# A change to a kernel

A Trainium2 kernel in Tile. Each change is traced through the code before it is run; then its result is given, and at the end why.

## The inputs

From the reference program:

~~~python
D_MODEL = 1024
BATCH = 1
SEQ = 1024
DEPTH = 1
GRID_W = 64
CTX_LEN = 256
D_MIX = D_MODEL
NA_HEADS = 8
NA_HEAD_DIM = 64
NA_WIN_H = 8
NA_WIN_W = 16
NA_W = NA_HEADS * NA_HEAD_DIM
ML_HEADS = 4
ML_QK_DIM = 64
ML_V_DIM = 128
ML_QK_W = ML_HEADS * ML_QK_DIM
ML_V_W = ML_HEADS * ML_V_DIM
ML_CHUNK = 128
ML_N_GATES = 4 * ML_HEADS
CONV_K = 5
ROPE_BASE = 10000.0
N_EXPERTS = 16
CAPACITY_FACTOR = 2
D_FF = 2816
LN_EPS = 1e-5
DEEPNORM_ALPHA = (2.0 * DEPTH) ** 0.25
DEEPNORM_BETA = (8.0 * DEPTH) ** -0.25
SPLITS = (NA_W, 2 * NA_W, 3 * NA_W, 3 * NA_W + ML_QK_W, 3 * NA_W + 2 * ML_QK_W, 3 * NA_W + 2 * ML_QK_W + ML_V_W, 3 * NA_W + 2 * ML_QK_W + 2 * ML_V_W)
D_IN = 3 * NA_W + 2 * ML_QK_W + 2 * ML_V_W + ML_N_GATES
kernel_name = "hybrid_natten_mlstm_ec_moe_dit_layer"
_drawn_inputs = setup_inputs
def setup_inputs(seed: int = 0) -> dict:
    key = jax.random.key(seed)
    ks = jax.random.split(key, 20)
    f32 = jnp.float32
    D = D_MODEL
    nrm = lambda k, shape, scale: jax.random.normal(k, shape, f32) * scale
    gate_base = np.concatenate([np.zeros(ML_HEADS), np.linspace(3.0, 6.0, ML_HEADS),
                                np.zeros(ML_HEADS), np.linspace(3.0, 6.0, ML_HEADS)]).astype(np.float32)
    return {
        "x": nrm(ks[0], (BATCH, SEQ, D), 1.0),
        "c": nrm(ks[1], (BATCH, D), 1.0),
        "ctx": nrm(ks[2], (BATCH, CTX_LEN, D), 1.0),
        "c_ctx": nrm(ks[3], (D,), 1.0),
        "w_ada": nrm(ks[4], (DEPTH, D, 6 * D), 0.5 * D ** -0.5),
        "b_ada": nrm(ks[5], (DEPTH, 6 * D), 0.02),
        "w_in": nrm(ks[6], (DEPTH, D, D_IN), D ** -0.5),
        "b_gate": jnp.asarray(gate_base)[None, :] + nrm(ks[7], (DEPTH, ML_N_GATES), 0.1),
        "conv_qk": nrm(ks[8], (DEPTH, CONV_K, 2 * ML_QK_W), CONV_K ** -0.5),
        "na_rel_bias": nrm(ks[9], (DEPTH, NA_HEADS, 2 * NA_WIN_H - 1, 2 * NA_WIN_W - 1), 0.1),
        "ml_norm_g": 1.0 + nrm(ks[10], (DEPTH, ML_V_W), 0.02),
        "w_out": nrm(ks[11], (DEPTH, D_MIX, D), DEEPNORM_BETA * D_MIX ** -0.5),
        "ln1_g": 1.0 + nrm(ks[12], (DEPTH, D), 0.02),
        "ln1_b": nrm(ks[13], (DEPTH, D), 0.02),
        "w_router": nrm(ks[14], (DEPTH, D, N_EXPERTS), D ** -0.5),
        "w_expert_gate": nrm(ks[15], (DEPTH, N_EXPERTS, D, D_FF), D ** -0.5),
        "w_expert_up": nrm(ks[16], (DEPTH, N_EXPERTS, D, D_FF), D ** -0.5),
        "w_expert_down": nrm(ks[17], (DEPTH, N_EXPERTS, D_FF, D), DEEPNORM_BETA * D_FF ** -0.5),
        "ln2_g": 1.0 + nrm(ks[18], (DEPTH, D), 0.02),
        "ln2_b": nrm(ks[19], (DEPTH, D), 0.02),
    }
def setup_inputs(seed=0):
    import zlib
    import numpy as np
    out = dict(_drawn_inputs(seed))
    spreads = {}
    factors = {'ctx': 4.282,
     'b_ada': 7.351,
     'na_rel_bias': 64.0,
     'ml_norm_g': 34.573,
     'ln1_g': 2.859,
     'ln1_b': 2.734,
     'ln2_g': 8.48,
     'ln2_b': 8.259}
    for name, (base, spread) in spreads.items():
        noise = np.random.default_rng([zlib.crc32(name.encode()), seed]).standard_normal(out[name].shape)
        drawn = base * np.exp(spread * noise) if base else spread * noise
        out[name] = jnp.asarray(drawn.astype(out[name].dtype))
    for name, factor in factors.items():
        out[name] = (out[name] * factor).astype(out[name].dtype)
    return out
~~~

## The kernel

This version passes the check below. Parts that the changes do not touch are left out, as marked.

~~~python
from contextlib import ExitStack
import numpy as np
import concourse.bass as bass
import concourse.tile as tile
from concourse import mybir
F32 = mybir.dt.float32
F32R = mybir.dt.float32r
BF16 = mybir.dt.bfloat16
I32 = mybir.dt.int32
AF = mybir.ActivationFunctionType
ALU = mybir.AluOpType
AX = mybir.AxisListType
PSUM = bass.MemoryType.PSUM
DRAM = bass.MemoryType.DRAM
D = 1024
SEQ = 1024
CTX = 256
NH = 8
MH = 4
NE = 16
# ... lines 21 to 29 left out
NKEY = {(rb, cb): ROWN[rb] * COLN[cb] for rb, cb in UNITS}
KOFF = {}
_o = 0
for _u in UNITS:
# ... lines 34 to 41 stand in the diff
    COFF[_n] = _o
    _o += 8 * _w
WTOT = _o
def _half_cols(base):
    h = np.arange(MH)[:, None] * 64
    j = np.concatenate([np.arange(16), np.arange(32, 48)])
    return (base + h + j).reshape(-1), (base + h + j + 16).reshape(-1)
def _chunk_cols():
    out = {}
    for n, base in (("qm", 1536), ("km", 1792)):
        a, b = _half_cols(base)
        out[n] = np.concatenate([a, b])
    out["vm0"] = np.concatenate([np.arange(2048, 2304), np.arange(3072, 3088)])
    out["vm1"] = np.arange(2304, 2560)
    out["va0"] = np.arange(1024, 1280)
    out["va1"] = np.arange(1280, 1536)
    out["om0"] = np.arange(2560, 2816)
# ... lines 59 to 77 left out
def _tables():
# ... lines 79 to 84 left out
    rope = np.stack([np.cos(ang), np.sin(ang)], 1).astype(f)
    p = np.arange(128)
    ident = np.eye(128, dtype=f)
# ... lines 88 to 91 left out
    cst = np.concatenate([ident, tri_f, tri_b, neg_f, neg_b], 1).astype(f)
    slots = np.tile(p.astype(f)[None, :], (128, 1))
    before = (p[None, :] < p[:, None]).astype(f)
# ... lines 95 to 98 left out
def prep(inp):
    a = {k: np.asarray(v) for k, v in inp.items()}
    def kt(m):
        return np.ascontiguousarray(m.reshape(8, 128, -1).transpose(1, 0, 2))
    cols = _chunk_cols()
    w_in = a["w_in"][0]
    wp = np.concatenate([kt(w_in[:, cols[n]]).reshape(128, -1) for n, _ in CHUNKS], 1)
# ... lines 106 to 109 left out
    tab = np.concatenate([a["na_rel_bias"][0].reshape(NH, -1), np.full((NH, 1), NEG, np.float32)], 1)
    bias = tab[:, _bias_index()]
    cc = np.stack([a["c"][0], a["c_ctx"]], 1)
    b_ada = a["b_ada"][0]
    rope, cst = _tables()
    def rows(v):
        return np.ascontiguousarray(np.broadcast_to(v[None, :], (128, v.shape[0])))
    out = {
# ... lines 118 to 124 stand in the diff
        "w_in": wp, "bias": np.ascontiguousarray(bias), "rope": rope, "cst": cst, "w_out": kt(a["w_out"][0]),
        "misc": np.ascontiguousarray(np.concatenate(
            [kt(cc).reshape(128, 16), b_ada[:2048].reshape(2, 8, 128).transpose(2, 1, 0).reshape(128, 16),
             rows(a["b_gate"][0]), a["ml_norm_g"][0].reshape(4, 128).T, conv.reshape(128, 20)], 1)),
        "b_ada2": np.ascontiguousarray(b_ada[2048:].reshape(32, 128)),
        "lnv": np.ascontiguousarray(np.stack([a[n][0] for n in ("ln1_g", "ln1_b", "ln2_g", "ln2_b")])),
        "w_router": kt(a["w_router"][0]),
# ... lines 132 to 134 left out
def f32(ap):
    return ap.bitcast(F32)
class K:
    def __init__(self, nc, tc, ctx, d, o):
        self.nc, self.tc, self.ctx, self.d, self.o = nc, tc, ctx, d, o
    def pool(self, **kw):
        return self.tc.tile_pool(reuse_waits="tile", **kw)
    def consts(self):
        nc, tc, d, ctx = self.nc, self.tc, self.d, self.ctx
        self.dram = ctx.enter_context(tc.tile_pool(name="dram", bufs=1, space=DRAM))
        self.cp = cp = ctx.enter_context(tc.tile_pool(name="cp", bufs=1))
# ... lines 146 to 148 left out
        self.b_ada = misc[:, 16:32].rearrange("p (a b) -> p a b", b=2)
        self.b_gate, self.mlg = misc[:, 32:48], misc[:, 48:52]
        self.conv = misc[:, 52:72].rearrange("p (a b) -> p a b", b=5)
        self.cst = cp.tile([128, 906], F32, name="cst")
        cst = self.cst[:, 0:640].rearrange("p (a b) -> p a b", a=5)
        self.ident = cst[:, 0, :]
        self.negm = (cst[:, 3, :], cst[:, 4, :])
        self.slots, self.before, self.tid = self.cst[:, 640:768], self.cst[:, 768:896], self.cst[:, 896:906]
# ... lines 157 to 161 left out
        self.zeros = cp.tile([128, 256], F32, name="zeros")
        nc.vector.memset(self.zeros, 0.0)
# ... lines 164 to 167 left out
        dr = self.dram
        self.AQ = [dr.tile([2, 128, SEQ], F32, name=f"AQ{p}") for p in range(4)]
        self.AK = [dr.tile([2, 128, SEQ + CTX], F32, name=f"AK{p}") for p in range(4)]
# ... lines 171 to 178 stand in the diff
        self.H2 = dr.tile([SEQ, D], F32, name="H2")
        self.ACC = dr.tile([SEQ, D], F32, name="ACC")
        self.AFF = cp.tile([128, 8, NE], F32, name="AFF")
        self.MIX = dr.tile([2, D, SEQ], F32, name="MIX")
    def consts_late(self):
        self.nc.sync.dma_start(self.cst, self.d["cst"])
# ... lines 185 to 191 stand in the diff
        self.up = es.enter_context(self.pool(name="up", bufs=1))
        self.wp = es.enter_context(self.pool(name="wp", bufs=2))
        self.ev = es.enter_context(self.pool(name="ev", bufs=2))
        self.mg = es.enter_context(self.pool(name="mg", bufs=1))
        self.pa = es.enter_context(self.pool(name="pa", bufs=3, space=PSUM))
        self.pm = es.enter_context(self.pool(name="pm", bufs=1, space=PSUM))
# ... lines 198 to 206 stand in the diff
            ahead += cost
            while ahead > 0:
                next(fill)
                next(fill)
                ahead -= 2.1
        cs.close()
        with self.pool(name="mp", bufs=1) as self.mp:
            for _ in self.mlstm():
                next(fill, None)
            for _ in fill:
                pass
        es.close()
    def bank(self, tag):
        return self.pm.tile([128, 512], F32, name=f"ps_{tag}", tag=tag)
    def start(self):
        nc, d, cv, up = self.nc, self.d, self.cv, self.up
        sc = up.tile([128, 8, 2], F32, name="sc")
        nc.scalar.activation(sc, self.cc, AF.Silu)
        mod = up.tile([128, 8, 2, 2], F32, name="mod")
        nc.vector.tensor_scalar(self.b_ada[:, :, 1], self.b_ada[:, :, 1], 1.0, None, op0=ALU.add)
        self.W = {}
        for n in ("km", "qm"):
            self.W[n] = [self.wp.tile([128, 8, 272], F32R, name=x) for x in ("wH", "wL")]
        banks = {("km", 0): [self.pa.tile([128, 512], F32, name="ps_in", tag="a") for _ in range(3)],
                 ("km", 1): [self.bank(t) for t in "sn"], ("qm", 0): [self.bank(t) for t in "kx"]}
        groups = [(n, m, 512 * i, 256 if i == 2 else 512, ps) for (n, m), bs in banks.items() for i, ps in enumerate(bs)]
# ... lines 233 to 276 stand in the diff
                ms = slice(128 * m, 128 * m + 128)
# ... lines 278 to 313 stand in the diff
        width = dict(CHUNKS)
        pend = []
        todo = iter([(n, q) for n in order[1:] for q in range(4)])
        st = {}
        def load():
            n, q = next(todo, (None, 0))
            if n:
                w = width[n]
                o = COFF[n] + 2 * q * w
                t = st[n, q] = self.wp.tile([128, 2, 272], F32, name="ws", bufs=3)
                nc.gpsimd.dma_start(t[:, :, :w], d["w_in"][:, o:o + 2 * w].rearrange("p (k w) -> p k w", k=2))
        def convert(n, q):
            if q == 0:
                self.W[n] = [self.wp.tile([128, 8, 272], F32R, name=x) for x in ("wH", "wL")]
            H, L = self.W[n]
            s, w, t = slice(2 * q, 2 * q + 2), width[n], st.pop((n, q))
# ... lines 330 to 339 left out
        for _ in range(3):
            load()
        for ci, n in enumerate(order):
            nxt = order[ci + 1] if ci + 1 < len(order) else None
            if n == "qm":
                pieces = [("c", 1, t0, 512, hh) for t0 in (0, 512) for hh in range(2)]
            elif n[0] == "p":
                pieces = [("c", m, t0, 512, hh) for m in range(2) for t0 in (0, 512) for hh in range(2)]
                pieces.append(("c", 1, 1024, 256, None))
            else:
                pieces = [("t", t, 0, width[n], None) for t in range(8 if n[:2] == "om" else 10)]
            if n == "qm":
                ps = self.pa.tile([128, 512], F32, name="ps_in", tag="a")
                H, L = self.W["km"]
                for k in range(8):
                    for i, (a, b) in enumerate(((H, self.uH), (L, self.uH), (H, self.uL))):
                        nc.tensor.matmul(ps[:, :256], a[:, k, 128:256], b[:, k, SEQ:], start=(k == 0 and i == 0),
                                         stop=(k == 7 and i == 2))
                pend.append(lambda ps=ps: self.take_xp("km", 1, SEQ, CTX, ps))
                yield
# ... lines 360 to 366 stand in the diff
                H, L = self.W[n]
                ks = range(8) if hh is None else range(4 * hh, 4 * hh + 4)
                for k in ks:
                    for i in range(3):
                        if kind == "c":
                            a, b = ((H, self.uH), (L, self.uH), (H, self.uL))[i]
                            l, r = a[:, k, 128 * m:128 * m + 128], b[:, k, t0:t0 + w]
                        else:
                            a, b = ((self.uH, H), (self.uH, L), (self.uL, H))[i]
                            l, r = a[:, k, 128 * m:128 * m + 128], b[:, k, :w]
                        nc.tensor.matmul(ps[:, :w], l, r, start=(k == 0 and i == 0), stop=(k == 7 and i == 2))
                yield
                while pend:
                    pend.pop()()
                if hh in (None, 1):
                    pend.append(lambda a=(n, kind, m, t0, w, ps): self.evac(*a))
# ... lines 383 to 389 left out
    def evac(self, n, kind, m, t0, w, ps):
        nc, ev = self.nc, self.ev
        if n == "qm":
            self.take_xp(n, m, t0, w, ps)
        elif n[0] == "p":
            p = int(n[1])
            e = ev.tile([128, 2, 512], F32R, name="ev")
            if m == 0:
                src = ps.rearrange("p (r b c) -> p r b c", r=8, b=4)
                hv, lv = (e[:, i].rearrange("p (b r c) -> p r b c", r=8, b=4) for i in range(2))
                nc.scalar.copy(hv, src)
                nc.vector.tensor_sub(lv, src, f32(hv))
                dst = self.AQ[p]
            else:
                nc.scalar.copy(e[:, 0, :w], ps[:, :w])
                nc.vector.tensor_sub(e[:, 1, :w], ps[:, :w], f32(e[:, 0, :w]))
                dst = self.AK[p]
            nc.sync.dma_start(dst.rearrange("s p t -> p s t")[:, :, t0:t0 + w], f32(e[:, :, :w]))
        else:
            c = int(n[2])
            ts = slice(128 * m, 128 * m + 128)
# ... lines 411 to 418 stand in the diff
            nh = 256 // hw
            e = ev.tile([128, 2, 512], F32R, name="ev")
            v = e[:, 0].rearrange("p (h s c) -> p h s c", h=nh, s=2)
            pv = ps[:, :256].rearrange("p (h c) -> p h c", h=nh)
            nc.scalar.copy(v[:, :, 0, :], pv)
# ... lines 424 to 429 stand in the diff
                nc.sync.dma_start(self.MV[c][ts], f32(v.rearrange("p h s c -> p h (s c)")))
    def gather_vals(self, c):
        for cb in range(4):
# ... lines 433 to 435 left out
    def take_xp(self, n, m, t0, w, ps):
        nc = self.nc
        if t0 == 0:
            x = self.xp[n, m] = self.cv.tile([128, SEQ + CTX + 8], F32, name="xp", tag="xp", bufs=4)
            for a, b in ((0, 2), (SEQ + 2, SEQ + 6), (SEQ + CTX + 6, SEQ + CTX + 8)):
                nc.gpsimd.memset(x[:, a:b], 0.0)
        x = self.xp[n, m]
        off = t0 + 2 if t0 < SEQ else t0 + 6
        nc.scalar.copy(x[:, off:off + w], ps[:, :w])
# ... lines 445 to 544 stand in the diff
            v = cols(dst)
            nc.vector.tensor_copy(v[:, 0, 2:10, :], G[:, 0:8, base:base + 4])
            nc.vector.tensor_copy(v[:, 0, 0:2, :], G[:, 8:10, base:base + 4])
            nc.vector.tensor_copy(v[:, 1, 2:10, :], G[:, 7::-1, base + 8:base + 12])
            nc.vector.tensor_copy(v[:, 1, 0:2, :], G[:, 9:7:-1, base + 8:base + 12])
        nc.vector.scalar_tensor_tensor(LF, FG, -1.0, FG, op0=ALU.mult, op1=ALU.max)
        nc.scalar.activation(LF, LF, AF.Exp, scale=-1.0)
        nc.scalar.activation(LF, LF, AF.Ln, bias=1.0)
        nc.vector.scalar_tensor_tensor(LF, FG, 0.0, LF, op0=ALU.min, op1=ALU.subtract)
        yield 2.0
        lH, lL = (self.mg.tile([128, 128], F32R, name=x) for x in ("lH", "lL"))
        nc.scalar.copy(lH, LF)
        nc.vector.tensor_sub(lL, LF, f32(lH))
        yield 0.3
        yield 0.0
        pc = self.bank("s")
        for dr in range(2):
            s = slice(64 * dr, 64 * dr + 64)
            nc.tensor.matmul(pc[:, s], self.tri[dr], lH[:, s], start=True, stop=False)
# ... lines 564 to 570 stand in the diff
        nc.vector.tensor_sub(AP, IG, BC)
        yield 0.3
# ... lines 573 to 580 stand in the diff
        am = self.mg.tile([128, 1], F32, name="am")
        nc.vector.tensor_copy(am[0:64], MX[0:64, 127:128])
        nc.vector.tensor_copy(am[64:128], MX[64:128, 0:1])
        yield 0.9
        yield 0.0
# ... lines 586 to 592 stand in the diff
        nc.vector.memset(ML, 0.0)
        vi, vl, va, vb = cols(MI), cols(ML), cols(AM), cols(BL)
        for j in range(10):
            nc.vector.tensor_max(vl[:, :, j, :], vi[:, :, j, :], va[:, :, j, :])
            if j < 9:
                nc.vector.tensor_add(vi[:, :, j + 1, :], vb[:, :, j, :], vl[:, :, j, :])
# ... lines 599 to 605 stand in the diff
        nc.vector.tensor_sub(self.WT, AP, ML)
        nc.vector.tensor_sub(self.INT, MI, MT)
        nc.vector.tensor_add(self.FL, BC, MT)
# ... lines 609 to 612 left out
        yield 1.0
    def mlstm(self):
# ... lines 615 to 618 left out
        nc.vector.tensor_copy(vH[:, :, 129:130], self.zeros[:, 0:10, None])
        nc.vector.tensor_copy(vL[:, :, 128:130], self.zeros[:, 0:20].rearrange("p (a b) -> p a b", b=2))
        X = {}
# ... lines 622 to 627 left out
        def load(h, part):
            src = self.MV[h // 2][:, h % 2, :].rearrange("(t p) (s c) -> p t s c", p=128, s=2)
            def vals(ts):
# ... lines 631 to 637 stand in the diff
                rows(k[0], 0, 0)
                rows(k[0], 1, 0)
            elif part == 7:
                rows(X["k2"][1], 0, 1)
                rows(X["k2"][1], 1, 1)
                vals(slice(3, 5))
            elif part == 8:
                vals(slice(2, 6, 3))
# ... lines 646 to 652 stand in the diff
            kt = X["kt"] = mp.tile([128, 10, 64], F32, name="mkt")
            nc.gpsimd.dma_start(kt, self.KTOK[:, 64 * h:64 * h + 64].rearrange("(t p) c -> p t c", p=128))
        def weigh(h, b):
            n = 2 if b < 4 else 1
            w32 = mp.tile([128, 2, 2, 64], F32, name="kw32")
            kt = X["kt"]
            for dr in range(2):
                t = tidx(dr, 2 * b)
                src = kt[:, t:t + n] if dr == 0 else kt[:, t:t - n:-1]
                w = colr(self.WT, h)[:, dr, 2 * b:2 * b + n]
                nc.gpsimd.tensor_tensor(w32[:, dr, :n], src, w[:, :, None].to_broadcast([128, n, 64]), op=ALU.mult)
            H = mp.tile([128, 2, 2, 2, 64], F32R, name="kwH", bufs=2)
            L = mp.tile([128, 2, 2, 2, 64], F32R, name="kwL", bufs=2)
            for i in range(2):
                nc.gpsimd.tensor_copy(H[:, :, :n, i, :], w32[:, :, :n])
            for i in range(2):
                nc.gpsimd.tensor_sub(L[:, :, :n, i, :], w32[:, :, :n], f32(H[:, :, :n, i, :]))
# ... lines 670 to 682 left out
        def scores_el(h, b):
# ... lines 684 to 692 left out
            H = mp.tile([128, 4, 128], F32R, name="mpH", bufs=2)
            L = mp.tile([128, 4, 128], F32R, name="mpL", bufs=2)
# ... lines 695 to 697 left out
        def step_pe(h, j):
            if j >= 2:
                q = X["q"][0]
                H, L = X["P", (j - 2) // 2]
# ... lines 702 to 727 left out
        def step_el(h, j):
# ... lines 729 to 755 left out
            if j >= 2:
# ... lines 757 to 761 left out
                hs = X["hs"]
                for dr in range(2):
                    t = tidx(dr, j)
                    if j < 6:
                        nc.scalar.activation(hs[:, t, :], x[:, dr, 0:128], AF.Copy, scale=r[:, dr])
                    else:
                        nc.vector.scalar_tensor_tensor(hs[:, t, :], x[:, dr, 0:128], r[:, dr], hs[:, t, :],
                                                       op0=ALU.mult, op1=ALU.add)
                        nc.vector.bn_stats(X["st"][:, t, :], hs[:, t, :])
        def tail(h, hs):
            sg = mp.tile([128, 8, 128], F32, name="msg")
            nc.gpsimd.dma_start(sg, self.SG[:, 128 * h:128 * h + 128].rearrange("(t p) c -> p t c", p=128))
            st = X.pop("st")
# ... lines 775 to 777 left out
            yield
            rs = mp.tile([128, 2, 8], F32, name="mrs")
            nc.gpsimd.tensor_add(rs[:, 0], mv[:, :, 1], self.eps.to_broadcast([128, 8]))
# ... lines 781 to 788 stand in the diff
                yield
                pt = self.bank("sn"[g])
                for i in range(4):
                    nc.tensor.transpose(pt[:, 128 * i:128 * i + 128], hs[:, 4 * g + i, :], self.ident)
                e = self.ev.tile([128, 2, 512], F32R, name="ev")
                nc.scalar.copy(e[:, 0], pt)
                nc.vector.tensor_sub(e[:, 1], pt, f32(e[:, 0]))
                nc.sync.dma_start(self.MIX[:, 512 + 128 * h:640 + 128 * h, 512 * g:512 * g + 512].rearrange(
                    "s p t -> p s t"), f32(e))
        rest = iter(())
        load_kt(0)
        for i in range(6, 10):
            load(0, i)
        for _ in range(4):
            yield
        for h in range(MH):
            hs = mp.tile([128, 8, 128], F32, name="mhs", bufs=2)
# ... lines 806 to 838 left out
            rest = tail(h, hs)
            next(rest)
        for _ in rest:
            yield
            yield
    def phase_att(self):
# ... lines 845 to 850 left out
        pt = es.enter_context(self.pool(name="pt", bufs=3, space=PSUM))
# ... lines 852 to 854 left out
        heads, vals, bias = {}, {}, {}
        def load_head(h):
            p, s = divmod(h, 2)
            rows = slice(64 * s, 64 * s + 64)
# ... lines 859 to 867 left out
        def load_vals(h, rb):
            hs = slice(128 * (h % 4), 128 * (h % 4) + 128)
# ... lines 870 to 941 left out
        def st_d(n):
# ... lines 943 to 945 left out
            for j in range(2):
                P = Pt[n][j]
# ... lines 948 to 956 left out
        def st_e(n):
            h, rb, cp = seq[n]
            tls, tc_ = T.pop(n)
            H = aw.tile([128, 10, 128], F32R, name="aPH")
            L = aw.tile([128, 10, 128], F32R, name="aPL")
# ... lines 962 to 971 left out
        def st_f(n):
            h, rb, cp = seq[n]
            H, L = PT.pop(n)
# ... lines 975 to 1072 left out
    def load_rows(self, i):
# ... lines 1074 to 1076 left out
        if i == 5:
            self.wr = rp.tile([128, 8, NE], F32, name="wr")
            self.nc.sync.dma_start(self.wr, d["w_router"])
            return
        pool, name, src = ((o, "AB", d["lnv"][1:2, :]), (o, "G2", self.ADA[:, 2 * D:3 * D]),
# ... lines 1082 to 1084 left out
    def mix_rows(self):
        nc, rp = self.nc, self.rp
        tmp = rp.tile([128, D], F32, name="tmp", tag="R0")
# ... lines 1088 to 1090 left out
    def load_out(self, kk):
# ... lines 1092 to 1094 left out
        ws = self.stage.tile([128, 2, D], F32, name="wo_st", tag="st")
# ... lines 1096 to 1099 left out
    def phase_tail(self, nexp=NE, final=True):
# ... lines 1101 to 1112 left out
        tiles = []
# ... lines 1114 to 1127 left out
        def load_to(n):
            while pos[0] < min(n, len(tiles)):
                i, kind, hh, src, kt, w = tiles[pos[0]]
# ... lines 1131 to 1134 left out
        def conv_to(n, eng=None):
            while pos[1] < min(n, len(tiles)):
                load_to(pos[1] + 4)
                i, kind, hh, src, kt, w = tiles[pos[1]]
                t = staged.pop(pos[1])
                pool = ring[pos[1] % 8]
                H = pool.tile([128, kt, w], F32R, name="weH", tag="weH")
                L = pool.tile([128, kt, w], F32R, name="weL", tag="weL")
# ... lines 1143 to 1153 left out
        G2, B2, AG, AB, g2, wr = self.G2, self.B2, self.AG, self.AB, self.g2, self.wr
# ... lines 1155 to 1175 left out
        def conv_out(k):
            ws = self.wo[k // 2][:, k % 2, :]
# ... lines 1178 to 1219 left out
        def transposed(t):
            h, hT[t] = hT[t], ow.tile([128, 8, 128], F32, name="hT", bufs=1)
            for i in range(2):
                pt = self.pT.tile([128, 4, 128], F32, name="ps_ht", tag="t")
# ... lines 1224 to 1246 left out
        def row_of(t):
            pt = self.pY.tile([128, 512], F32, name="ps_r", tag="y")
# ... lines 1249 to 1253 left out
        def rank(t, e):
# ... lines 1255 to 1257 left out
            junk = rp.tile([128, 128], BF16, name="junk")
# ... lines 1259 to 1340 left out
        X = {0: self.tokens_of(info[0][2], mx)}
        conv_to(8)
        def mm_gu(i, kind, x):
# ... lines 1344 to 1347 left out
            for k in range(8):
                H, L = conv[i, kind, k // 4] if s < 5 else conv[i, kind, 0]
# ... lines 1350 to 1360 left out
        def trans(i, hh):
            n = 4 if steps[i][1] < 5 else 2
            pt = self.pT.tile([128, 4, 128], F32, name="ps_hT", tag="t")
# ... lines 1364 to 1370 left out
        def down(i, h, py):
            e, s = steps[i]
            n = 4 if s < 5 else 2
            for k in range(n):
                H, L = conv[i, "d", k // 2]
# ... lines 1376 to 1438 left out
    def topk_pieces(self, wk):
# ... lines 1440 to 1442 left out
        def load():
            for i in range(2):
                pt = self.pT.tile([128, 512], F32, name="ps_r", tag="t")
                for k in range(4):
                    nc.tensor.transpose(pt[:NE, 128 * k:128 * k + 128], self.AFF[:, 4 * i + k, :], self.ident)
                nc.scalar.copy(wk[0][:, 512 * i:512 * i + 512], pt[:NE])
# ... lines 1449 to 1457 left out
        def back():
            pt = self.pT.tile([128, 8, NE], F32, name="ps_r", tag="t")
# ... lines 1460 to 1469 left out
    def index_of(self, e, oh, mx, last=False):
# ... lines 1471 to 1491 left out
    def tokens_of(self, xe, mx):
# ... lines 1493 to 1495 left out
        for i in range(2):
            pt = self.pT.tile([128, 4, 128], F32, name="ps_xe", tag="t")
# ... lines 1498 to 1521 left out
        junk = rp.tile([128, D], BF16, name="junk", tag="oh")
# ... lines 1523 to 1578 left out
~~~

## The check

Each version is built for the chip and then run in the instruction-level simulator with its race detector on. The run must end, and the outputs must be finite and agree with the reference within bounds. A version can fail by a data race, a semaphore race, a deadlock, NaN or inf, wrong values, a read of memory that it has not written, or a refusal by the build. The simulator fills memory that was never written with NaN and refuses most reads of bytes that still belong to an earlier tile. Tile gives a tile its slot at its first write; tiles of one tag take their slots in the order in which the code first writes them, while other ready work may be reordered; a deadlock over slots is found when the kernel is built.

## Change 1, to the kernel above

~~~diff
--- before.py
+++ after.py
@@ -34,8 +34,8 @@
     KOFF[_u] = _o
     _o += NKEY[_u]
 NKT = _o
-CHUNKS = [("km", 256), ("qm", 256), ("vm0", 272), ("vm1", 256), ("om0", 256), ("om1", 256),
-          ("va0", 256), ("va1", 256), ("p0", 256), ("p1", 256), ("p2", 256), ("p3", 256)]
+CHUNKS = [("km", 256), ("qm", 256), ("vm0", 272), ("vm1", 256), ("va0", 256), ("om0", 256),
+          ("om1", 256), ("va1", 256), ("p0", 256), ("p1", 256), ("p2", 256), ("p3", 256)]
 COFF = {}
 _o = 0
 for _n, _w in CHUNKS:
@@ -118,7 +118,7 @@
         "xcT": kt(np.concatenate([a["x"][0], a["ctx"][0]], 0).T), "x": a["x"][0],
         "crow": np.ascontiguousarray(np.stack([a["c"][0], a["c_ctx"]])[None]),
         "w_ada1": np.ascontiguousarray(a["w_ada"][0][:, :2048].reshape(8, 128, 2, 4, 2, 128)[:, :, :, :, 0].transpose(
-            1, 3, 0, 2, 4)).reshape(128, 4, 8, 256),
+            1, 3, 2, 0, 4)).reshape(128, 4, 2, 1024),
         "w_ada3": np.ascontiguousarray(a["w_ada"][0][:, :2048].reshape(1024, 2, 4, 2, 128)[:, :, :, 1].transpose(
             3, 2, 1, 0)),
         "w_ada2": np.ascontiguousarray(a["w_ada"][0][:, 2048:].T),
@@ -171,8 +171,8 @@
         self.AV = [dr.tile([SEQ + CTX, 512], F32, name=f"AV{p}") for p in range(2)]
         self.AVC = [[dr.tile([16 * COLN[cb], 512], F32, name=f"AVC{p}{cb}") for cb in range(4)] for p in range(2)]
         self.MV = [dr.tile([SEQ + CTX, 2, 256], F32, name=f"MV{p}") for p in range(2)]
-        self.MQ = dr.tile([MH, 2, 2, 32, SEQ], F32, name="MQ")
-        self.MK = dr.tile([MH, 2, 2, 32, SEQ], F32, name="MK")
+        self.MQ = dr.tile([2, 2, MH * 32, SEQ], F32, name="MQ")
+        self.MK = dr.tile([2, 2, MH * 32, SEQ], F32, name="MK")
         self.KTOK = dr.tile([SEQ + CTX, 256], F32, name="KTOK")
         self.SG = dr.tile([SEQ, 512], F32, name="SG")
         self.ADA = dr.tile([1, 4 * D], F32, name="ADA")
@@ -185,7 +185,6 @@
         self.G = self.mg.tile([128, 10, 16], F32, name="G")
         self.trir = self.mg.tile([128, 2, 128], F32R, name="trir")
         self.tri = (self.trir[:, 0, :], self.trir[:, 1, :])
-        self.nc.vector.tensor_copy(self.trir, self.cst[:, 128:384].rearrange("p (a b) -> p a b", a=2))
     def phase_front(self):
         nc, tc, d = self.nc, self.tc, self.d
         es = ExitStack()
@@ -198,9 +197,10 @@
         es.enter_context(tc.manual_schedule())
         self.uH = self.up.tile([128, 8, SEQ + CTX], F32R, name="uH")
         self.uL = self.up.tile([128, 8, SEQ + CTX], F32R, name="uL")
+        with self.pool(name="sv", bufs=1) as self.cv:
+            banks = self.start()
         cs = ExitStack()
         self.cv = cs.enter_context(self.pool(name="cv", bufs=1))
-        banks = self.start()
         fill = self.fills()
         ahead = 0.0
         for cost in self.conv_steps(banks):
@@ -233,44 +233,43 @@
         pad = self.bank("y")
         wa, u, ws = {}, {}, {}
         def load(k):
-            wa[k] = cv.tile([128, 2, D], F32, name="wa", tag="w8", bufs=2)
-            if k % 2:
-                nc.sync.dma_start(wa[k], d["w_ada3"][:, k // 2])
-            else:
-                nc.sync.dma_start(wa[k].rearrange("p a b -> p (a b)"), d["w_ada1"][:, k // 2].rearrange("p t c -> p (t c)"))
-            u[k] = cv.tile([128, SEQ + CTX + 8], F32, name="u32", tag="xp", bufs=4)
+            wa[k] = cv.tile([128, 2, D], F32, name="wa", bufs=3)
+            src = d["w_ada3" if k % 2 else "w_ada1"][:, k // 2]
+            for i in (range(2) if k == 0 else (slice(0, 2),)):
+                nc.sync.dma_start(wa[k][:, i], src[:, i])
+            u[k] = cv.tile([128, SEQ + CTX], F32, name="u32", bufs=4)
             nc.sync.dma_start(u[k][:, :SEQ + CTX], d["xcT"][:, k, :])
             ws[k] = self.wp.tile([128, 2, 272], F32, name="ws", bufs=3)
             for i, n in enumerate(("km", "qm")):
                 o = COFF[n] + 256 * k
                 nc.sync.dma_start(ws[k][:, i, :256], d["w_in"][:, o:o + 256])
         def ada(k):
-            if k % 2:
-                for i in range(2):
-                    for c in range(2):
-                        nc.vector.tensor_tensor_reduce(junk, wa[k][:, i], rows[c], 1.0, self.b_ada[:, k, i:i + 1],
-                                                       ALU.mult, ALU.add, mod[:, k, i, c:c + 1])
-                return
-            w = wa[k].rearrange("p a b -> p (a b)").rearrange("p (t c) -> p t c", t=8)
+            w = wa[k].rearrange("p i (t c) -> p i t c", t=8)
             for i in range(2):
                 for t in range(8):
-                    nc.tensor.matmul(pad[:, 4 * k + 2 * i:4 * k + 2 * i + 2], w[:, t, 128 * i:128 * i + 128],
-                                     sc[:, t, :], start=(t == 0), stop=(t == 7))
+                    nc.tensor.matmul(pad[:, 4 * k + 2 * i:4 * k + 2 * i + 2], w[:, i, t, :], sc[:, t, :],
+                                     start=(t == 0), stop=(t == 7))
+        def ada_v(k, i):
+            for c in range(2):
+                nc.vector.tensor_tensor_reduce(junk, wa[k][:, i], rows[c], 1.0, self.b_ada[:, k, i:i + 1],
+                                               ALU.mult, ALU.add, mod[:, k, i, c:c + 1])
         def ada_b(k):
             if k % 2 == 0:
                 nc.vector.tensor_tensor(mod[:, k], pad[:, 4 * k:4 * k + 4].rearrange("p (a c) -> p a c", a=2),
                                         self.b_ada[:, k, :, None].to_broadcast([128, 2, 2]), op=ALU.add)
-        def split(k):
-            v = u[k]
+        def split_w(k):
             for i, n in enumerate(("km", "qm")):
                 H, L = self.W[n]
                 nc.scalar.copy(H[:, k, :256], ws[k][:, i, :256])
-                nc.vector.tensor_sub(L[:, k, :256], ws[k][:, i, :256], f32(H[:, k, :256]))
+                nc.gpsimd.tensor_sub(L[:, k, :256], ws[k][:, i, :256], f32(H[:, k, :256]))
+        def split(k):
+            v = u[k]
             for c, (a, b) in enumerate(((0, SEQ), (SEQ, SEQ + CTX))):
                 nc.vector.tensor_scalar(v[:, a:b], v[:, a:b], mod[:, k, 1, c:c + 1], mod[:, k, 0, c:c + 1],
                                         op0=ALU.mult, op1=ALU.add)
             nc.scalar.copy(self.uH[:, k, :], v[:, :SEQ + CTX])
-            nc.vector.tensor_sub(self.uL[:, k, :], v[:, :SEQ + CTX], f32(self.uH[:, k, :]))
+        def split_l(k):
+            nc.vector.tensor_sub(self.uL[:, k, :], u[k][:, :SEQ + CTX], f32(self.uH[:, k, :]))
         def mm(k):
             for n, m, t0, w, ps in groups:
                 H, L = self.W[n]
@@ -278,36 +277,44 @@
                 for i, (a, b) in enumerate(((H, self.uH), (L, self.uH), (H, self.uL))):
                     nc.tensor.matmul(ps[:, :w], a[:, k, ms], b[:, k, t0:t0 + w], start=(k == 0 and i == 0),
                                      stop=(k == 7 and i == 2))
-        rows = [cv.tile([128, D], F32, name="scr"), cv.tile([128, D], F32, name="scx", tag="ro", bufs=3)]
-        junk = cv.tile([128, D], F32, name="junk", tag="ro", bufs=3)
+        rows = [cv.tile([128, D], F32, name="scr"), cv.tile([128, D], F32, name="scx")]
+        junk = cv.tile([128, D], F32, name="junk")
         load(0)
         for c in range(2):
             nc.sync.dma_start(rows[c], d["crow"][:, c].to_broadcast([128, D]))
             nc.scalar.activation(rows[c], rows[c], AF.Silu)
         load(1)
         load(2)
-        self.scr = rows[0]
         self.ada_r = self.mg.tile([128, 32], F32, name="ada_r")
+        split_w(0)
         ada(0)
         ada_b(0)
         split(0)
-        ada(1)
+        ada_v(1, 1)
+        split_l(0)
+        split_w(1)
+        ada_v(1, 0)
         split(1)
         for k in range(8):
             mm(k)
+            if k % 2 == 0 and k + 2 < 8:
+                ada(k + 2)
             if k + 3 < 8:
                 load(k + 3)
-            if k == 0:
+            if k == 4:
                 self.consts_late()
+            if k + 2 < 8:
+                split_w(k + 2)
+            n = k + 2 + (k + 1) % 2
+            if n < 8:
+                ada_v(n, n - k - 2)
+            if k + 1 < 8:
+                split_l(k + 1)
             if k % 2 == 0 and k + 2 < 8:
-                ada(k + 2)
                 ada_b(k + 2)
+            if k + 2 < 8:
                 split(k + 2)
-                ada(k + 3)
-                split(k + 3)
         return banks
-    def ada_row(self, n, w):
-        self.nc.vector.tensor_tensor_reduce(w, w, self.scr, 1.0, 0.0, ALU.mult, ALU.add, self.ada_r[:, n:n + 1])
     def fills(self):
         nc, d = self.nc, self.d
         order = ["qm"] + [n for n, _ in CHUNKS if n not in ("km", "qm")]
@@ -360,7 +367,7 @@
                 yield
             if n in ("p1", "p2"):
                 self.gather_vals(int(n[1]) - 1)
-            at = [min(2 + q, len(pieces) - 1) for q in range(4)]
+            at = [q if n == "qm" else 2 + q for q in range(4)]
             for pi, (kind, m, t0, w, hh) in enumerate(pieces):
                 if hh in (None, 0):
                     ps = self.pa.tile([128, 512], F32, name="ps_in", tag="a")
@@ -411,8 +418,7 @@
             if n[:2] == "om":
                 s = ev.tile([128, 256], F32, name="evs")
                 nc.scalar.activation(s, ps[:, :256], AF.Exp, scale=-1.0)
-                nc.vector.tensor_scalar(s, s, 1.0, None, op0=ALU.add)
-                nc.vector.reciprocal(s, s)
+                nc.scalar.activation(s, s, AF.Copy, bias=1.0)
                 nc.sync.dma_start(self.SG[ts, 256 * c:256 * c + 256], s)
                 return
             hw = 64 if n[:2] == "va" else 128
@@ -424,6 +430,7 @@
             nc.vector.tensor_sub(v[:, :, 1, :], pv, f32(v[:, :, 0, :]))
             if w > 256:
                 nc.vector.tensor_tensor(self.G[:, m, :], ps[:, 256:272], self.b_gate, op=ALU.add)
+                self.g_done += 1
             if n[:2] == "va":
                 nc.sync.dma_start(self.AV[c][ts], f32(e[:, 0]))
             else:
@@ -445,100 +452,146 @@
     def conv_steps(self, banks):
         nc, cv, d = self.nc, self.cv, self.d
         self.xp = {}
+        self.g_done = 0
         for n, m in (("km", 0), ("km", 1), ("qm", 0)):
             for i, ps in enumerate(banks[n, m]):
                 self.take_xp(n, m, 512 * i, 256 if i == 2 else 512, ps)
-        rope = cv.tile([128, 2, SEQ], F32, name="rope", tag="w8", bufs=2)
-        nc.gpsimd.dma_start(rope, d["rope"])
-        yield 1
+        rope = cv.tile([128, 2, SEQ], F32, name="rope")
+        nc.sync.dma_start(rope, d["rope"])
+        rows = self.ada_rows()
+        next(rows)
+        self.tri_cast()
+        sides = []
+        def side():
+            c = next(rows, 0.0)
+            for g in list(sides):
+                r = next(g, None)
+                if r is None:
+                    sides.remove(g)
+                else:
+                    c += r
+            return c
         def conv(n, m, out):
             ti = m + (0 if n == "qm" else 2)
             cw = self.conv[:, ti, :]
             x = self.xp[n, m]
-            y = cv.tile([128, SEQ + CTX], F32, name="y", bufs=2)
+            y = cv.tile([128, SEQ + CTX], F32, name="y", bufs=3)
             out.append(y)
-            for o, w, i0 in [(0, SEQ, 0)] + ([] if n == "qm" else [(SEQ, CTX, SEQ + 4)]):
+            parts = [(0, SEQ, 0)] + ([] if n == "qm" else [(SEQ, CTX, SEQ + 4)])
+            for o, w, i0 in parts:
                 nc.scalar.activation(y[:, o:o + w], x[:, i0:i0 + w], AF.Copy, scale=cw[:, 0:1])
+            for o, w, i0 in parts:
                 for j in range(1, 5):
                     nc.vector.scalar_tensor_tensor(y[:, o:o + w], x[:, i0 + j:i0 + j + w], cw[:, j:j + 1], y[:, o:o + w],
                                                    op0=ALU.mult, op1=ALU.add)
                     yield 1.2 if w == SEQ else 0.4
+                    if w == SEQ:
+                        yield side()
             e = SEQ if n == "qm" else SEQ + CTX
             nc.scalar.activation(y[:, :e], y[:, :e], AF.Silu)
-        def ro():
-            return cv.tile([128, SEQ], F32, name="ro", bufs=3)
+        def ktok(o1, o2, y1, y2):
+            def take(t, pt):
+                kt = self.ev.tile([128, 256], F32, name="evs")
+                nc.scalar.copy(kt.rearrange("p (h i c) -> p i h c", h=4, i=2),
+                               pt[:, :256].rearrange("p (i h c) -> p i h c", h=4, i=2))
+                nc.sync.dma_start(self.KTOK[128 * t:128 * t + 128, :], kt)
+            last = None
+            for t in range(10):
+                pt = self.bank("n" if t % 2 else "s")
+                for i, (o, y) in enumerate(((o1, y1), (o2, y2))):
+                    src = o[:, 128 * t:128 * t + 128] if t < 8 else y[:, 128 * t:128 * t + 128]
+                    nc.tensor.transpose(pt[:, 128 * i:128 * i + 128], src, self.ident)
+                if last:
+                    take(*last)
+                last = (t, pt)
+                yield 0.0
+            take(*last)
         cos, sin = rope[:, 0, :], rope[:, 1, :]
+        gates = None
         for n in ("km", "qm"):
             ys = []
             for m in range(2):
+                while m and n == "qm" and kt in sides:
+                    yield side()
                 yield from conv(n, m, ys)
+                if gates is None and self.g_done == 10:
+                    gates = self.gates()
+                    sides.append(gates)
+            yield side()
             y1, y2 = ys
-            o1, o2, t = ro(), ro(), ro()
+            o1, t = (cv.tile([128, SEQ], F32, name="ro", bufs=2) for _ in range(2))
+            nc.vector.tensor_mul(o1, y1[:, :SEQ], cos)
             nc.gpsimd.tensor_mul(t, y2[:, :SEQ], sin)
-            nc.vector.tensor_mul(o1, y1[:, :SEQ], cos)
+            nc.gpsimd.tensor_mul(y2[:, :SEQ], y2[:, :SEQ], cos)
             yield 1.2
-            nc.vector.tensor_mul(o2, y1[:, :SEQ], sin)
+            nc.vector.tensor_mul(y1[:, :SEQ], y1[:, :SEQ], sin)
             yield 1.2
+            yield side()
             nc.vector.tensor_sub(o1, o1, t)
-            nc.gpsimd.tensor_mul(t, y2[:, :SEQ], cos)
             yield 1.2
-            nc.vector.tensor_add(o2, o2, t)
+            yield side()
+            nc.vector.tensor_add(y1[:, :SEQ], y1[:, :SEQ], y2[:, :SEQ])
             yield 1.2
             s, dst = (0.125, self.MQ) if n == "qm" else (1.0, self.MK)
-            for i, o in enumerate((o1, o2)):
+            for i, o in enumerate((o1, y1)):
                 for h2 in range(2):
                     sl = slice(512 * h2, 512 * h2 + 512)
                     e = cv.tile([128, 2, 644], F32R, name="re", tag="xp", bufs=4)[:, :, :512]
                     nc.scalar.activation(e[:, 0], o[:, sl], AF.Copy, scale=s)
                     nc.vector.scalar_tensor_tensor(e[:, 1], o[:, sl], s, f32(e[:, 0]), op0=ALU.mult, op1=ALU.subtract)
-                    for h in range(MH):
-                        nc.sync.dma_start(dst[h, :, i, :, sl].rearrange("s c t -> c s t"), f32(e[32 * h:32 * h + 32]))
-                    yield 1.0
+                    nc.sync.dma_start(dst[:, i, :, sl].rearrange("s c t -> c s t"), f32(e))
+                    yield 0.7
+                    yield side()
             if n == "km":
-                for t in range(10):
-                    kt = self.ev.tile([128, 256], F32, name="evs")
-                    pt = self.bank("n" if t % 2 else "s")
-                    for i, (o, y) in enumerate(((o1, y1), (o2, y2))):
-                        src = o[:, 128 * t:128 * t + 128] if t < 8 else y[:, 128 * t:128 * t + 128]
-                        nc.tensor.transpose(pt[:, 128 * i:128 * i + 128], src, self.ident)
-                    nc.scalar.copy(kt.rearrange("p (h i c) -> p i h c", h=4, i=2),
-                                   pt[:, :256].rearrange("p (i h c) -> p i h c", h=4, i=2))
-                    nc.sync.dma_start(self.KTOK[128 * t:128 * t + 128, :], kt)
-                    yield 0.6
+                kt = ktok(o1, y1, y1, y2)
+                sides.append(kt)
+        while self.g_done < 10:
+            yield 1.3
+        if gates is None:
+            sides.append(self.gates())
+        while True:
+            c = side()
+            if not c and not sides:
+                break
+            yield c
+    def tri_cast(self):
+        self.nc.vector.tensor_copy(self.trir, self.cst[:, 128:384].rearrange("p (a b) -> p a b", a=2))
+    def ada_rows(self):
+        nc, d, cv = self.nc, self.d, self.cv
+        scr = cv.tile([128, D], F32, name="scr")
+        nc.sync.dma_start(scr, d["crow"][:, 0].to_broadcast([128, D]))
         ws = {}
-        def rest(n):
-            ws[n] = cv.tile([128, 2, D], F32, name="wa2", tag="w8", bufs=2)
-            nc.gpsimd.dma_start(ws[n], d["w_ada2"][256 * n:256 * n + 256].rearrange("(i p) k -> p i k", p=128))
-        rest(0)
-        gates = self.gates()
-        for n in range(16):
-            if n + 1 < 16:
-                rest(n + 1)
+        def load(n):
+            if n < 32:
+                ws[n] = cv.tile([128, D], F32, name="wr", bufs=2)
+                nc.sync.dma_start(ws[n], d["w_ada2"][128 * n:128 * n + 128])
+        load(0)
+        load(1)
+        nc.scalar.activation(scr, scr, AF.Silu)
+        yield
+        for n in range(32):
             w = ws.pop(n)
-            for i in range(2):
-                self.ada_row(2 * n + i, w[:, i])
-                yield 1.3
-                yield next(gates, 0.0)
+            nc.vector.tensor_tensor_reduce(w, w, scr, 1.0, 0.0, ALU.mult, ALU.add, self.ada_r[:, n:n + 1])
+            yield 1.3
+            load(n + 2)
+        yield 0.01
         pt = self.bank("k")
         nc.tensor.transpose(pt[:32, :128], self.ada_r, self.ident)
         row = self.mg.tile([32, 128], F32, name="ada_row")
         nc.sync.dma_start(row, d["b_ada2"])
+        yield 0.01
         nc.vector.scalar_tensor_tensor(row, pt[:32, :128], self.tid[:32, 9:10], row, op0=ALU.add, op1=ALU.add)
         nc.sync.dma_start(self.ADA.rearrange("o (n p) -> (o n) p", p=128), row)
-        for c in gates:
-            yield c
     def gates(self):
         nc = self.nc
-        tmp = [self.cv.tile([128, 10, 128], F32, name="gt", tag="xp", bufs=4) for _ in range(2)]
-        tmp = [t[:, i, :] for t in tmp for i in range(10)]
-        def t(name):
-            return tmp.pop()
+        tmp = self.cv.tile([128, 8, 128], F32, name="gt", tag="xp", bufs=4)
+        IG, LF, FG, BC, BL, ML, MP, MT = (tmp[:, i, :] for i in range(8))
+        MX, AM, MI = IG, LF, FG
         def keep(name):
             return self.mg.tile([128, 128], F32, name=name)
         def cols(ap):
             return ap.rearrange("p (d j h) -> p d j h", d=2, h=4)
         G = self.G
-        IG, LF, FG = t("IG"), t("LF"), t("FG")
         nc.vector.memset(IG, 0.0)
         nc.vector.memset(FG, 80.0)
         for dst, base in ((IG, 0), (FG, 4)):
@@ -564,7 +617,6 @@
             nc.tensor.matmul(pc[:, s], self.tri[dr], lL[:, s], start=False, stop=True)
         nc.tensor.matmul(pc[:, 128:256], self.ones_r, lH, start=True, stop=False)
         nc.tensor.matmul(pc[:, 128:256], self.ones_r, lL, start=False, stop=True)
-        BC, BL = t("BC"), t("BL")
         nc.scalar.copy(BC, pc[:, 0:128])
         nc.scalar.copy(BL, pc[:, 128:256])
         self.AP = AP = keep("AP")
@@ -573,8 +625,7 @@
         yield 0.0
         pa = self.bank("n")
         nc.tensor.transpose(pa[:, :128], AP, self.ident)
-        z, MX = t("gz"), t("MX")
-        nc.vector.memset(z, 0.0)
+        z = self.zeros[:, 0:128]
         nc.vector.tensor_tensor_scan(MX[0:64], z[0:64], pa[0:64, :128], NEG, op0=ALU.add, op1=ALU.max)
         nc.vector.tensor_tensor_scan(MX[64:128, ::-1], z[64:128], pa[64:128, 127::-1], NEG, op0=ALU.add,
                                      op1=ALU.max)
@@ -586,7 +637,6 @@
         pm = self.bank("s")
         nc.tensor.transpose(pm[:, 0:128], am.to_broadcast([128, 128]), self.ident)
         nc.tensor.transpose(pm[:, 128:256], MX, self.ident)
-        AM, MI, ML, MP = t("AM"), t("MI"), t("ML"), t("MP")
         nc.scalar.copy(AM, pm[:, 0:128])
         nc.scalar.copy(MP, pm[:, 128:256])
         nc.vector.memset(MI, 0.0)
@@ -599,7 +649,6 @@
             if j % 3 == 2:
                 yield 0.8
         self.SP, self.WT, self.INT, self.FL, self.NM = (keep(n) for n in ("SP", "WT", "INT", "FL", "NM"))
-        MT = t("MT")
         nc.vector.tensor_max(MT, MI, MP)
         nc.vector.tensor_scalar(self.NM, MT, -1.0, None, op0=ALU.mult)
         nc.vector.tensor_sub(self.SP, MI, ML)
@@ -631,7 +680,7 @@
                 for i in range(2):
                     nc.sync.dma_start(f32(v[:, ts, i, 0:128]), src[:, ts, i])
             def rows(t, i, b):
-                nc.sync.dma_start(f32(t[64 * i:64 * i + 64]), self.MK[h, b].rearrange("a c t -> (a c) t"))
+                nc.sync.dma_start(f32(t[64 * i:64 * i + 64]), self.MK[b, :, 32 * h:32 * h + 32, :])
             if part == 6:
                 vals(slice(8, 10))
                 k = X["k2"] = [mp.tile([128, SEQ], F32R, name=x) for x in ("mkH", "mkL")]
@@ -646,7 +695,7 @@
                 vals(slice(1, 7, 5))
             else:
                 q = mp.tile([128, SEQ], F32R, name="mq")
-                nc.sync.dma_start(f32(q), self.MQ[h].rearrange("s a c t -> (s a c) t"))
+                nc.sync.dma_start(f32(q), self.MQ[:, :, 32 * h:32 * h + 32, :].rearrange("s a c t -> (s a) c t"))
                 vals(slice(0, 8, 7))
                 X["q"] = (q, *X["k2"])
         def load_kt(h):
@@ -781,8 +830,12 @@
             nc.gpsimd.tensor_tensor(rs[:, 1], rs[:, 0], self.mhalf.to_broadcast([128, 8]), op=ALU.pow)
             nc.gpsimd.tensor_sub(hs, hs, mv[:, :, 0:1].to_broadcast([128, 8, 128]))
             nc.gpsimd.tensor_mul(hs, hs, rs[:, 1, :, None].to_broadcast([128, 8, 128]))
+            for i in range(2):
+                nc.vector.reciprocal(sg[:, 2 * i:2 * i + 2], sg[:, 2 * i:2 * i + 2])
+            yield
+            for i in range(2, 4):
+                nc.vector.reciprocal(sg[:, 2 * i:2 * i + 2], sg[:, 2 * i:2 * i + 2])
             nc.gpsimd.tensor_mul(hs, hs, sg)
-            yield
             yield
             yield
             for g in range(2):
~~~

### Trace

1. The diff in order.
   - CHUNKS: va0 moves ahead of om0/om1.
   - `w_ada1` becomes (128,4,2,1024).
   - MQ/MK become [2,2,128,SEQ] in DRAM.
   - The `trir` cast moves to `tri_cast`.
   - `start` runs in its own pool "sv", then closes; "cv" opens after it.
   - `start`: wa bufs 3, u32 bufs 4, ada_v/split_w/split_l split out, one subtraction on gpsimd, consts_late at k==4.
   - `at` changes. SG holds 1+exp(-x); `g_done` counts vm0 evacuations.
   - conv_steps: side generators (ada_rows, gates, ktok), y bufs 3, ro bufs 2, in-place rotation, banks s/n/k.
   - gates: one "gt" tile of tag xp with aliased names.
   - mlstm: new MK/MQ reads. tail: reciprocals of sg.

2. Layouts. `reshape(8,128,2,4,2,128)[:,:,:,:,0]` has axes t,p,i,kk,c. Transpose (1,3,2,0,4) gives p,kk,i,t,c, so `"p i (t c) -> p i t c"` with t=8 and `w[:, i, t, :]` pick the intended block. w_ada3 is already (128,4,2,1024). COFF and `wp` both follow CHUNKS, so the chunk move is consistent.

3. Is anything in `start` read before it is written? Preamble: load 0,1,2; split_w(0), ada(0), ada_b(0), split(0), ada_v(1,1), split_l(0), split_w(1), ada_v(1,0), split(1). At k=0: mm(0), ada(2), load(3), split_w(2), n=3 so ada_v(3,1), split_l(1), ada_b(2), split(2). At k=1: load(4), split_w(3), ada_v(3,0), split_l(2), split(3). Both halves of mod[3] exist by then. At k=5: n=7, i=0, then split(7). At k=6: split_l(7), before mm(7). Everything mm(k) reads is written.

4. Can slots in `start` lock? wa: load(3) needs wa[0] (done), load(4) wa[1] (both ada_v done), load(5) wa[2] (ada(2) at k=0), load(7) wa[4] (ada(4) at k=2). ws, three slots: load(5) needs split_w(2), emitted at k=0. u, four slots: load(5) at k=2 needs split_l(1), emitted at k=0. Every slot wait points backwards.

5. The pad bank: each ada group starts and stops before the next. The Trainium skill's PSUM page says a starting matmul clears bits, not data, over its bank. Finished columns survive, and ada_b reads them.

6. consts_late at k==4 writes cst and creates G and trir. `start` uses none of them; tri_cast and every evac come later. Closed.

7. Does `next(fill)` run out? Fill yields: qm 10, vm0/vm1/va0 60, om 32, va1 20, p chunks 72, total 194. Costs: rows 41.6, convs 22.4, rotations 9.6, re 5.6, gates about 6.9, total about 86. At 2.1 per two fills that is about 82 to 84. It does not run out, and the remainder goes to mlstm. om1 ends near 102, before any tail reads SG.

8. When do gates start? The last vm0 evac pops on the 32nd fill. Conv km0 costs 4×2.5+1.6=11.6, six rounds, 12 fills: g_done below 10. After km1 the total is 23.2, twelve rounds, 24 fills: g_done is 6, still below 10. Gates are appended after the first qm conv, behind ktok, with all of G written.

9. Do gates and ktok lock over banks s and n? ktok leaves one bank unread across each yield. If gates took that bank and then queued its ACT copies ahead of ktok's copy, ACT and PE would wait on each other. Side calls between the km convs and ktok's append: one after the km convs, two in the rotation, four in re, seven in all; gates is not in `sides` yet. Gates yields before `pm`: 2.0, 0.3, 0.0, 0.3, 0.0, 0.9, 0.0: seven. Gates comes behind ktok in `sides`: it takes s for `pc` in a call where ktok leaves n unread, its `pa` on n queues no ACT copy, and `pm=self.bank("s")` is transposed and copied to AM and MP only after ktok's last take. Later printed gates code takes no bank; a few of its lines are left out. The lock does not form.

10. Inside ktok: t=1 writes n, then take(0) reads s; t=2 writes s after that read. The last take follows the loop. Closed.

11. Tag xp, four slots: km0, km1, qm0, qm1. gt takes a freed slot, and the re tiles cycle through the remaining free ones, each released by its own emitted DMA. y: qm1 is the fourth tile and needs km0's slot, which ktok reads; `while m and n == "qm" and kt in sides` drains ktok first. ro: the qm o1 comes after that drain too.

12. Rotation: o1=y1·cos, t=y2·sin, y2=y2·cos, y1=y1·sin, o1-=t, y1+=y2. Old values are read before each overwrite, and columns past SEQ stay intact for `y[:, 128 * t:...]` at t=8,9. Correct.

13. Gates aliases: MX=IG, and IG was last read in AP=IG-BC. AM=LF, last read for lL. MI=FG, last read in the LF minimum. MT has its own block. z is zeros, 256 wide. Sound.

14. ada_rows: `load(n + 2)` follows use of n with two slots. The tail emits the ADA write when `next(rows, 0.0)` exhausts it. The loop ends only with c zero and no sides, so nothing is dropped.

15. SG: the ACT Copy with bias 1.0 gives 1+exp(-x). The tail inverts blocks 0–3, then 4–7, before `tensor_mul(hs, hs, sg)`. All eight are covered.

16. MK/MQ: writes put row 32h+c at [s,i,32h+c]. Reads take [b,:,32h:32h+32] in order a,c for 64 rows, and (s a),c for 128 rows: the same rows as before. The source is 3-D against a 2-D tile with equal element counts. No printed line shows whether the builder refuses that; this risk remains.

17. Space. cv old: 16384+20608+4096+12288+10240=63616. New: 20608+8192+15360+8192+4096+8192=64640, so +1024. Others: up 82112, wp 34816+6528, ev 10240, mg about 6430, cp at least 5450. The printed sum is 210216 against about 208 KiB. The remainder, about 2,600 bytes, must cover the cp tiles left out, which seem small. sv is 24576+20480+12288=57344, smaller than cv.

18. at for qm is 0..3: the vm0 convert needs km's wH, whose last reader, the ctx group, is emitted before piece 0. Closed.

19. Forecast: nothing printed fails. The riskiest new access is the shared s/n banks, closed by the order of `sides`. Space and the mismatched DMA shapes leave some chance of a build refusal.

Verdict before the run: it passes the check (chance of passing: 73 in 100).

### Result

The version passed the check.

## Why change 1 passed

A near version deadlocked:

~~~text
DeadlockException: Deadlock detected!
Tile y_1381 (needed by I-1382, InstActivation from kernel.py::482) is waiting for a slot of tag 'y' (without tag= or offset=, a tile's tag is its name) of pool 'cv' (bufs=3); all of that tag's slots are held by y_1197, y_560, y_713.
Tile ps_in_1465 (needed by I-1466, InstMatmult from kernel.py::384) is waiting for a slot of tag 'a' of pool 'pa' (bufs=3); all of that tag's slots are held by ps_in_1346, ps_in_1384, ps_in_1435.
If the tiles on a line above must be live at the same time, raise bufs= for their tag or give some of them another tag.
  line 1615, in kernel: with tile.TileContext(nc) as tc:
~~~

From that version to this one (the hunks that bear on the fault; 5 others are left out):

~~~diff
--- before.py
+++ after.py
@@ -491,15 +491,20 @@
             nc.scalar.activation(y[:, :e], y[:, :e], AF.Silu)
         def ktok(o1, o2, y1, y2):
+            def take(t, pt):
+                kt = self.ev.tile([128, 256], F32, name="evs")
+                nc.scalar.copy(kt.rearrange("p (h i c) -> p i h c", h=4, i=2),
+                               pt[:, :256].rearrange("p (i h c) -> p i h c", h=4, i=2))
+                nc.sync.dma_start(self.KTOK[128 * t:128 * t + 128, :], kt)
+            last = None
             for t in range(10):
-                kt = self.ev.tile([128, 256], F32, name="evs")
                 pt = self.bank("n" if t % 2 else "s")
                 for i, (o, y) in enumerate(((o1, y1), (o2, y2))):
                     src = o[:, 128 * t:128 * t + 128] if t < 8 else y[:, 128 * t:128 * t + 128]
                     nc.tensor.transpose(pt[:, 128 * i:128 * i + 128], src, self.ident)
+                if last:
+                    take(*last)
+                last = (t, pt)
                 yield 0.0
-                nc.scalar.copy(kt.rearrange("p (h i c) -> p i h c", h=4, i=2),
-                               pt[:, :256].rearrange("p (i h c) -> p i h c", h=4, i=2))
-                nc.sync.dma_start(self.KTOK[128 * t:128 * t + 128, :], kt)
-                yield 0.0
+            take(*last)
         cos, sin = rope[:, 0, :], rope[:, 1, :]
         gates = None
@@ -507,4 +512,6 @@
             ys = []
             for m in range(2):
+                while m and n == "qm" and kt in sides:
+                    yield side()
                 yield from conv(n, m, ys)
                 if gates is None and self.g_done == 10:
@@ -537,5 +544,6 @@
                     yield side()
             if n == "km":
-                sides.append(ktok(o1, y1, y1, y2))
+                kt = ktok(o1, y1, y1, y2)
+                sides.append(kt)
         while self.g_done < 10:
             yield 1.3
~~~

The weakest place is the `y` tag. It has `bufs=3` and four tiles: two for km, two for qm. The fourth, in `conv("qm", 1, ...)`, needs the first km slot, and `ktok` still reads that tile for its transposes.

Between the append of `ktok` and that conv there are only four `side()` calls, in the first qm conv. The line `while m and n == "qm" and kt in sides:` keeps calling `side()` until `ktok` has emitted its last transposes and copies. Ten yields plus the ending make eleven calls, so seven remain for the loop.

The near version lacked the loop, and its `ktok` had twenty yields. Four calls emitted only t=0 and t=1. Its message names `y_1381`, needed by an InstActivation, with the slots held by `y_1197`, `y_560` and `y_713`. Likely that activation stood on ACT ahead of the `nc.scalar.copy` that drains the transposes, while the remaining transposes kept the old tile live. The waiting `ps_in_1465` is likely a consequence: its evacuations also use ACT.

The rule, from the message and the check text: a tile waits at its first write until a slot is released. Under `manual_schedule`, a release that depends on later-emitted work on the same queue never comes; that part is inferred. Halving the yields alone would still leave `ktok` unfinished after four calls (not run).

On a chip. No chip run of this version is shown, and a pass in the simulator leaves that open.

The trace in hindsight. Step 11 decided it: "drains `ktok` first" names the right tile, slot and line.



The result settles step 16's doubt about a 3-D source into a 2-D tile and step 17's space doubt. Step 17 guessed that the remaining cp tiles "seem small"; steps 9 and 18 lean on left-out lines, for the later gates code and for where `convert` runs.

To carry over. When work is deferred into side generators under a manual schedule, count the calls made before the next first write of every tag whose tile the generator still reads, and look for a line that drains it first.
